# A change to a kernel

A Trainium2 kernel in Tile. Each change is traced through the code before it is run; then its result is given, and at the end why.

## The inputs

From the reference program:

~~~python
D_MODEL = 1024
BATCH = 1
SEQ = 1024
DEPTH = 2
CHUNK = 64
N_A_LAYERS = DEPTH // 2
N_B_LAYERS = DEPTH - N_A_LAYERS
GMLP_BLOCK = 128
GMLP_WIDTH = D_MODEL
GMLP_GROUPS = 8
GMLP_GROUP_DIM = GMLP_WIDTH // GMLP_GROUPS
N_HEADS = 16
HEAD_DIM = D_MODEL // N_HEADS
LEFT_CHUNKS = 8
BAND = (LEFT_CHUNKS + 1) * CHUNK
PAD = LEFT_CHUNKS * CHUNK
REL_CLIP = 128
REL_SIZE = 2 * REL_CLIP + 1
D_FF = ((8 * D_MODEL // 3 + 127) // 128) * 128
CONV_WIDTH = 3
EPS = 1e-6
NEG_INF = -1e30
kernel_name = "hybrid_gmlp_chunkattn_yoco_convffn"
_drawn_inputs = setup_inputs
def setup_inputs(seed: int = 0) -> dict:
    key = jax.random.key(seed)
    ks = jax.random.split(key, 20)
    nrm = lambda k, shape, s: jax.random.normal(k, shape, jnp.float32) * s
    gain = lambda k, shape: 1.0 + nrm(k, shape, 0.02)
    HD = N_HEADS * HEAD_DIM
    return {
        "x": nrm(ks[0], (BATCH, SEQ, D_MODEL), 1.0),
        "a_norm_g": gain(ks[1], (N_A_LAYERS, D_MODEL)),
        "a_w_in": nrm(ks[2], (N_A_LAYERS, D_MODEL, 2 * GMLP_WIDTH), D_MODEL ** -0.5),
        "a_v_norm_g": gain(ks[3], (N_A_LAYERS, GMLP_WIDTH)),
        "a_w_s": nrm(ks[4], (N_A_LAYERS, GMLP_GROUPS, GMLP_BLOCK, GMLP_BLOCK), GMLP_BLOCK ** -0.5),
        "a_b_s": 1.0 + nrm(ks[5], (N_A_LAYERS, GMLP_GROUPS, GMLP_BLOCK), 0.01),
        "a_w_out": nrm(ks[6], (N_A_LAYERS, GMLP_WIDTH, D_MODEL), GMLP_WIDTH ** -0.5),
        "kv_norm_g": gain(ks[7], (D_MODEL,)),
        "w_kv": nrm(ks[8], (D_MODEL, 2 * HD), D_MODEL ** -0.5),
        "b_norm_g": gain(ks[9], (N_B_LAYERS, D_MODEL)),
        "b_w_q": nrm(ks[10], (N_B_LAYERS, D_MODEL, HD), D_MODEL ** -0.5),
        "b_rel_bias": nrm(ks[11], (N_B_LAYERS, N_HEADS, REL_SIZE), 0.5),
        "b_w_o": nrm(ks[12], (N_B_LAYERS, HD, D_MODEL), HD ** -0.5),
        "f_norm_g": gain(ks[13], (DEPTH, D_MODEL)),
        "f_w_in": nrm(ks[14], (DEPTH, D_MODEL, 2 * D_FF), D_MODEL ** -0.5),
        "f_conv_w": nrm(ks[15], (DEPTH, CONV_WIDTH, 2 * D_FF), CONV_WIDTH ** -0.5),
        "f_conv_b": nrm(ks[16], (DEPTH, 2 * D_FF), 0.01),
        "f_w_down": nrm(ks[17], (DEPTH, D_FF, D_MODEL), D_FF ** -0.5),
        "final_norm_g": gain(ks[18], (D_MODEL,)),
    }
def setup_inputs(seed=0):
    import zlib
    import numpy as np
    out = dict(_drawn_inputs(seed))
    spreads = {}
    factors = {'a_norm_g': 2.825,
     'a_v_norm_g': 6.2,
     'a_b_s': 8.0,
     'kv_norm_g': 8.0,
     'b_norm_g': 8.0,
     'f_norm_g': 3.267,
     'f_conv_b': 6.822,
     'final_norm_g': 8.412,
     'b_rel_bias': 3.492}
    for name, (base, spread) in spreads.items():
        noise = np.random.default_rng([zlib.crc32(name.encode()), seed]).standard_normal(out[name].shape)
        drawn = base * np.exp(spread * noise) if base else spread * noise
        out[name] = __import__('jax').numpy.asarray(drawn.astype(out[name].dtype))
    for name, factor in factors.items():
        out[name] = (out[name] * factor).astype(out[name].dtype)
    return out
~~~

## The kernel

This version passes the check below. Parts that the changes do not touch are left out, as marked.

~~~python
from contextlib import ExitStack
from itertools import chain, cycle
import numpy as np
import concourse.bass as bass
import concourse.tile as tile
from concourse import mybir
from concourse._compat import with_exitstack
F32 = mybir.dt.float32
F32R = mybir.dt.float32r
AF = mybir.ActivationFunctionType
ALU = mybir.AluOpType
AX = mybir.AxisListType
PSUM = bass.MemoryType.PSUM
DRAM = bass.MemoryType.DRAM
P = 128
T = 1024
D = 1024
H = 512
KD = D // P
NB = T // P
FF = 2816
NF = FF // P
NP = NF // 2
NH = 16
START = 58
LAG = 2
EPS = 1e-6
NEG = -1e30
C_AG, C_VG, C_KVG, C_BG, C_FG = 0, 8, 16, 24, 32
C_CW = 48
C_CB = C_CW + 2 * 3 * 2 * NF
C_B256 = C_CB + 2 * 2 * NF
C_N = C_B256 + NH
def f32(ap):
    return ap.bitcast(F32)
@with_exitstack
def trunk(ctx: ExitStack, tc: tile.TileContext, x, a_win, a_wv, a_wst, a_bs, a_wout, w_kv, w_q, w_o,
          f_win, f_wdown, bias, cst, consts, fgain, out):
    nc = tc.nc
    V, S, G = nc.vector, nc.scalar, nc.gpsimd
    ctx.enter_context(tc.manual_schedule(engines={mybir.EngineType.PE}))
    clock, pending, inside = [0.0], [], [False]
    behind = {}
    def tick(n=H):
        clock[0] += max(n / 2400, 0.107) + 0.0025
        if inside[0]:
            return
        inside[0] = True
        while pending and pending[0][0] <= clock[0]:
            pending.pop(0)[2]()
        inside[0] = False
    def put_off(us, fn):
        pending.append((clock[0] + us, len(pending), fn))
        pending.sort(key=lambda e: e[0])
    def catch_up():
        while pending:
            pending.pop(0)[2]()
    cp = ctx.enter_context(tc.tile_pool(name="cp", bufs=1))
    yp = ctx.enter_context(tc.tile_pool(name="yp", bufs=16))
    wp = ctx.enter_context(tc.tile_pool(name="wp", bufs=4))
    dp = ctx.enter_context(tc.tile_pool(name="dp", bufs=1, space=DRAM))
    psum = {}
    def open_psum(n, bufs, small=4):
        psum["ctx"], psum["n"] = ExitStack(), n
        psum["a"] = psum["ctx"].enter_context(tc.tile_pool(name="pj", bufs=bufs, space=PSUM, reuse_waits="tile"))
        open_small(small)
    def open_small(bufs=4):
        psum["s"] = psum["ctx"].enter_context(tc.tile_pool(name="sm", bufs=bufs, space=PSUM, reuse_waits="tile"))
    raws = {}
    def open_raw(bufs):
        raws["ctx"] = ExitStack()
        raws["p"] = raws["ctx"].enter_context(tc.tile_pool(name="wr", bufs=bufs, reuse_waits="tile"))
    def new_raw(shape, name="raw"):
        return raws["p"].tile(shape, F32, tag="raw", name=name)
    def open_places():
        psum["ctx"], psum["turn"] = ExitStack(), ExitStack()
        psum["up"], psum["gate"] = [None] * 2, [None] * 2
        for i, ctx, side in ((0, "ctx", "right"), (1, "turn", "left")):
            pool = psum[ctx].enter_context(tc.tile_pool(name=f"pl{i}", bufs=1, space=PSUM, side=side, reuse_waits="tile"))
            for n in ("up", "gate"):
                psum[n][i] = pool.tile([P, T], F32, tag=n, name=n)
        psum["banks"] = cycle([psum["gate"][1][:, hs] for hs in halves])
    def close_psum():
        psum["ctx"].close()
    def psA(name):
        return psum["a"].tile([P, psum["n"]], F32, tag="ps", name=name)
    def psS(name):
        if "banks" in psum:
            return next(psum["banks"])
        return psum["s"].tile([P, H], F32, tag="ps", name=name)
    cc = cp.tile([P, C_N], F32, name="cc")
    ident = cp.tile([P, P], F32, name="ident")
    ones = cp.tile([P, P], F32, name="ones")
    mhalf = cp.tile([P, NB], F32, name="mhalf")
# ... lines 95 to 98 left out
    def col(c):
        return cc[:, c:c + 1]
    def split(hi, lo, src, eng=V):
        behind[S] = S.copy(hi, src)
        return eng.tensor_tensor(lo, src, f32(hi), op=ALU.subtract)
    class Halves:
        def __init__(self, tiles):
            self.tiles = [t.rearrange("p (k c) -> p k c", c=P) for t in tiles]
        def __getitem__(self, i):
            return self.tiles[i[1] // 4][i[0], i[1] % 4, i[2]]
    def new_w():
        return wp.tile([P, H], F32R, tag="whi", name="whi"), wp.tile([P, H], F32R, tag="wlo", name="wlo")
    def load_w(src, gain=None, pool=None, new=None, lo=None):
        raw = new_raw([P, KD, P])
        nc.sync.dma_start(raw, src)
        if gain is not None:
            with tc.issue_after(behind[G].ins):
                G.tensor_tensor(raw, raw, cc[:, gain:gain + KD].unsqueeze(2).broadcast_to([P, KD, P]), op=ALU.mult)
        if pool:
            w = tuple(pool.tile([P, T], F32R, tag=n, name=n).rearrange("p (k c) -> p k c", c=P) for n in ("whi", "wlo"))
            split(*w, raw, lo or V)
            return w
        ws = [(new or new_w)() for _ in range(2)]
        for i in range(2):
            split(*ws[i], raw.rearrange("p k c -> p (k c)")[:, halves[i]], lo if lo and i else V)
        return tuple(Halves(t) for t in zip(*ws))
    def proj(ps, w, xs):
        for _ in products(ps, w, xs, range(KD), KD - 1):
            pass
    def products(ps, w, xs, ks, last):
        wh, wl = w
        n = ps.shape[1]
        for k in ks:
            while xs[k] is None:
                pending.pop(0)[2]()
            nc.tensor.matmul(ps, wh[:, k, :], xs[k][0], start=k == 0, stop=False)
            tick(n)
            yield
            nc.tensor.matmul(ps, wl[:, k, :], xs[k][0], start=False, stop=False)
            tick(n)
            yield
        for k in ks:
            nc.tensor.matmul(ps, wh[:, k, :], xs[k][1], start=False, stop=k == last)
            tick(n)
            yield
    halves = [slice(0, H), slice(H, T)]
    def rstd_of(sums, n, pool):
        v = pool.tile([P, NB], F32, tag="st", name="st")
        r = pool.tile([P, NB], F32, tag="st", name="st")
        behind["mean"] = V.tensor_scalar(v[:, :n], sums, 1.0 / D, EPS, op0=ALU.mult, op1=ALU.add)
        behind[G] = G.tensor_tensor(r[:, :n], v[:, :n], mhalf[:, :n], op=ALU.pow)
        return r
    def spread(r, pool):
        dg = pool.tile([P, 4, P], F32, tag="f", name="dg")
        V.tensor_tensor(dg, ident.unsqueeze(1).broadcast_to([P, 4, P]),
                        r[:, 0:4].unsqueeze(2).broadcast_to([P, 4, P]), op=ALU.mult)
        bc = psS("bc")
        nc.tensor.matmul(bc, ones, dg.rearrange("p a b -> p (a b)"), start=True, stop=True)
        return bc
    accs = [2]
    def square_sum(acc, h, m, pool, cs=slice(0, H), apart=False, eng=(2,)):
        if m < 2:
            acc.append(pool.tile([P, H], F32, tag="acc", name="acc", bufs=accs[0]))
            S.activation(acc[m], h, AF.Square)
            return
        sq = pool.tile([P, H], F32, tag="f", name="sq")
# ... lines 165 to 170 left out
        (G if m in eng else V).tensor_tensor(a, a, sq, op=ALU.add)
        if m == KD - 2 and not (apart and cs.start):
            V.tensor_tensor(a, a, acc[1][:, cs], op=ALU.add)
    def rstd_rows(acc, pool, then, cs=slice(0, H)):
        pt = psS("pm")
        sums = [acc[0][:, cs], *([acc[1][:, cs]] if len(acc) > 2 and cs.start else []), *acc[2:]]
        n = (cs.stop - cs.start) // P
        for k, a in enumerate(sums):
            for i in range(n):
                nc.tensor.matmul(pt[:, i:i + 1], a[:, i * P:(i + 1) * P], ones[:, 0:1], start=k == i == 0,
                                 stop=k == len(sums) - 1, skip_group_check=True)
                tick(0)
        then(rstd_of(pt[:, :n], n, pool))
    def new_y():
        return yp.tile([P, H], F32R, tag="yh", name="yh"), yp.tile([P, H], F32R, tag="yl", name="yl")
    def norm_tile(h, bc, k, gain, pool):
        y = pool.tile([P, H], F32, tag="f", name="y")
        if gain is None:
            V.tensor_tensor(y, h, bc, op=ALU.mult)
        else:
            V.scalar_tensor_tensor(y, h, col(gain + k), bc, op0=ALU.mult, op1=ALU.mult)
        yh, yl = new_y()
        lo = split(yh, yl, y, V if k % 2 else G)
        if k == KD - 1:
            behind[V] = lo
        return yh, yl
    class Row:
        def __init__(self, parts):
            self.parts = parts
        def __getitem__(self, i):
            t = i[1].start // H
            return self.parts[t][i[0], i[1].start - t * H:i[1].stop - t * H]
    def new_h(pool):
        q = {jt: pool.tile([P, 4, H], F32, name="h%d%d" % jt) for jt in ((0, 1), (1, 0), (1, 1), (0, 0))}
        return q, [Row([q[k // 4, t][:, k % 4, :] for t in range(2)]) for k in range(KD)]
    def norm(h, acc, t, gain, ys):
        def scale(r):
            bc = spread(r, npl)
            def tile_k(k):
                ys[t][k] = norm_tile(h[k][:, halves[t]], bc, k, gain, npl)
            for k in range(KD):
                put_off(0.9 * k, lambda k=k: tile_k(k))
        put_off(8.5, lambda: rstd_rows(acc, npl, lambda r: put_off(2.9 if t else 6.0, lambda: scale(r))))
    LEFT = {1: "A11", 2: "A12", 3: "S4", 4: "A22", 5: "S1", 6: "S2", 7: "S3"}
    RIGHT = {1: "B11", 2: "B21", 3: "B22", 4: "T4", 5: "T1", 6: "T2", 7: "T3"}
    tpool, late = {}, []
    def new_x():
        return {n: [None] * 4 for n in ("B12", *RIGHT.values())}
    def new_t():
        return tuple(tpool["p"].tile([P, H], F32R, tag=n, name=n) for n in ("th", "tl"))
    def norm_first(h, acc, gain, X, waits=(4.0, 6.0), lo=None):
        def scale(r):
            bc = spread(r, npl)
            def tile_k(k):
                y = h[k][:, halves[0]]
                V.scalar_tensor_tensor(y, y, col(gain + k), bc, op0=ALU.mult, op1=ALU.mult)
                X["B21" if k >= 4 else "B11"][k % 4] = b = new_y()
                split(*b, y, lo or (V if k % 2 else G))
            for k in range(KD):
                put_off(0.9 * k, lambda k=k: tile_k(k))
        put_off(waits[0], lambda: rstd_rows(acc, npl, lambda r: put_off(waits[1], lambda: scale(r))))
    def norm_second(h, acc, gain, X, wait=3.6):
        def scale(r):
            bc = spread(r, npl)
            def ys_of(k):
                return [[h[i][:, hs] for hs in halves] for i in (k, k + 4)]
            def part(n, k, new, y, eng=V):
                X[n][k] = b = new()
                split(*b, y, eng)
            def row(work, parts):
                for k, fn in enumerate(work):
                    fn(k)
                    if k:
                        parts(k - 1)
                parts(len(work) - 1)
            def scaled(k):
                y = h[k][:, halves[1]]
                V.scalar_tensor_tensor(y, y, col(gain + k), bc, op0=ALU.mult, op1=ALU.mult)
            def t1(k):
                (y11, y12), _ = ys_of(k)
                V.tensor_tensor(y11, y12, y11, op=ALU.subtract)
            def t2(k):
                (y11, y12), (y21, y22) = ys_of(k)
                V.tensor_tensor(y12, y22, y12, op=ALU.subtract)
                V.tensor_tensor(y22, y22, y11, op=ALU.subtract)
                G.tensor_tensor(y21, y21, y22, op=ALU.subtract)
            with tc.manual_schedule(engines={mybir.EngineType.DVE}):
                row([scaled] * KD, lambda k: part("B22" if k >= 4 else "B12", k % 4, new_y if k >= 4 else new_t,
                                                  h[k][:, halves[1]], G if k % 2 else V))
                row([t1] * 4, lambda k: part("T1", k, new_y, ys_of(k)[0][0]))
                row([t2] * 4, lambda k: part("T2", k, new_t, ys_of(k)[1][1]))
            late.extend(lambda k=k: part("T3", k, new_t, ys_of(k)[0][1]) for k in range(4))
            late.extend(lambda k=k: part("T4", k, new_t, ys_of(k)[1][0]) for k in range(4))
        put_off(wait, lambda: rstd_rows(acc, npl, lambda r: put_off(3.2, lambda: scale(r))))
    def product(ps, w, xs, first):
        wh, wl = (a.rearrange("p (k c) -> p k c", c=P) for a in w)
        for k in range(4):
            while xs[k] is None:
                pending.pop(0)[2]()
            nc.tensor.matmul(ps, wh[:, k, :], xs[k][0], start=first and k == 0, stop=False, skip_group_check=True)
            tick()
            nc.tensor.matmul(ps, wl[:, k, :], xs[k][0], start=False, stop=False, skip_group_check=True)
            tick()
        for k in range(4):
            nc.tensor.matmul(ps, wh[:, k, :], xs[k][1], start=False, stop=k == 3, skip_group_check=True)
            tick()
    def block_sum(A, n, new, eng):
        if n not in A:
            a, b, op = {"S1": ("A21", "A22", ALU.add), "S2": ("S1", "A11", ALU.subtract),
                        "S3": ("A11", "A21", ALU.subtract), "S4": ("A12", "S2", ALU.subtract)}[n]
            a, b = block_sum(A, a, new, eng), block_sum(A, b, new, eng)
            A[n] = new()
            eng.tensor_tensor(A[n], a, b, op=op)
        return A[n]
    h_ctx = ExitStack()
    hp = h_ctx.enter_context(tc.tile_pool(name="hp", bufs=1, side="right", reuse_waits="tile"))
    npool_ctx = ExitStack()
    npl = npool_ctx.enter_context(tc.tile_pool(name="npl", bufs=3, side="right", reuse_waits="tile"))
    h_all, h = new_h(hp)
    hsave = [dp.tile([KD, P, T], F32, name=f"hsave{i}") for i in range(3)]
    hx = dp.tile([KD, P, T], F32, name="hx")
    ga = {n: [dp.tile([P, H], F32, name=f"ga{n}{k}") for k in range(4)] for n in RIGHT.values()}
    da = {f"S{i}": dp.tile([P, 4, H], F32, name=f"dA{i}") for i in range(1, 5)}
    open_psum(H, 4)
    open_raw(4)
    X = new_x()
    accs[0] = 3
    a_ctx, v_ctx, u_ctx = ExitStack(), ExitStack(), ExitStack()
    a1 = a_ctx.enter_context(tc.tile_pool(name="a1", bufs=1, reuse_waits="tile"))
    a2 = a_ctx.enter_context(tc.tile_pool(name="a2", bufs=2, reuse_waits="tile"))
    cw = v_ctx.enter_context(tc.tile_pool(name="cw", bufs=7, reuse_waits="tile"))
    a8 = v_ctx.enter_context(tc.tile_pool(name="a8", bufs=8, reuse_waits="tile"))
    ax = v_ctx.enter_context(tc.tile_pool(name="ax", bufs=2, reuse_waits="tile"))
    ws = a1.tile([P, KD, 2 * P], F32R, name="ws")
    bsb = a1.tile([P, KD, P], F32, name="bsb")
    ys = [[None] * KD, [None] * KD]
    rs, rb, vr = [None] * 2, [None] * 2, [None] * 2
    vs = [[h_all[c, t] for c in range(2)] for t in range(2)]
    class Half:
        def __init__(self, t):
            self.t, self.held = t, None
            self.st = a2.tile([P, 4], F32, tag="xst", name="xst")
            self.st2 = a2.tile([P, 4, 2], F32, tag="xst2", name="xst2")
            self.vst = a2.tile([P, 4, 2], F32, tag="vst", name="vst")
            self.vms = a2.tile([P, 4], F32, tag="vms", name="vms")
            self.xs = [[None] * 2 for _ in range(4)]
        def load(self, j):
            t = self.t
            for i in range(4):
                self.xs[i][j] = a8.tile([P, H], F32, tag="x", name="xt")
                behind["x"] = nc.sync.dma_start(self.xs[i][j], x[t * H + i * P:t * H + (i + 1) * P, halves[j]])
        def arrive(self, k, then=None, fill=None):
# ... lines 323 to 333 left out
            xT = (npl if k % 3 == 2 else ax).tile([P, H], F32, tag="f" if k % 3 == 2 else "xT", name="xT")
# ... lines 335 to 337 left out
        def save(self):
            if self.held:
                k, xT = self.held
                nc.sync.dma_start(hx[k, :, halves[self.t]], xT)
                self.held = None
        def squares(self, j, blocks):
            for i in blocks:
                junk = npl.tile([P, H], F32, tag="f", name="sq")
                S.activation(junk, self.xs[i][j], AF.Square, accum_out=self.st2[:, i, j:j + 1])
        def stats(self):
            V.tensor_reduce(self.st, self.st2, axis=AX.X, op=ALU.add)
            rs[self.t] = rstd_of(self.st, 4, npl)
        def spread(self):
            rb[self.t] = a2.tile([P, H], F32, tag="rb", name="rb")
            S.copy(rb[self.t], spread(rs[self.t], npl))
        def gelu(self, c, n, ps):
            S.activation(vs[self.t][c][:, n, :], ps, AF.Gelu_apprx_tanh, scale=rs[self.t][:, n:n + 1])
        def square(self, c, n):
            junk = npl.tile([P, H], F32, tag="f", name="sq")
            S.activation(junk, vs[self.t][c][:, n, :], AF.Square, accum_out=self.vst[:, n, c:c + 1])
        def norm(self):
            V.tensor_reduce(self.vms, self.vst, axis=AX.X, op=ALU.add)
            vr[self.t] = rstd_of(self.vms, 4, npl)
    class Columns:
        def __init__(self, c):
            self.cs, self.w, self.raw = halves[c], [None] * KD, {}
        def load(self, k, raw=None):
            raw = new_raw([P, 2, H]) if raw is None else raw
            nc.sync.dma_start(raw, a_wv[k * P:(k + 2) * P, self.cs].rearrange("(j p) c -> p j c", p=P))
            self.raw[k], self.raw[k + 1] = raw[:, 0, :], raw[:, 1, :]
        def split(self, k, lo=V):
            self.w[k] = new_w() if k == KD - 1 else tuple(cw.tile([P, H], F32R, tag=n, name=n) for n in ("ch", "cl"))
            split(*self.w[k], self.raw[k], lo)
    def by_tile(ps, t, n, c, ks=range(KD)):
        ns = slice(n * P, (n + 1) * P)
        for k in ks:
            (ah, al), (bh, bl) = (y[:, ns] for y in ys[t][k]), cols[c].w[k]
            for i, (a, b) in enumerate(((ah, bh), (ah, bl), (al, bh))):
                nc.tensor.matmul(ps, a, b, start=k == i == 0, stop=k == KD - 1 and i == 2)
                tick()
    def warm(n):
        for _ in range(n):
            nc.tensor.matmul(idle[:, 0:P], ones, ones, start=True, stop=True)
# ... lines 381 to 390 left out
    def multiply(t, k):
        for n in range(4):
            by_tile(pss[t][n], t, n, 0, (k,))
# ... lines 394 to 435 left out
    def load_ws():
        wsf = new_raw([P, KD, P], "wsf")
        with tc.issue_after(behind["x"].ins):
            nc.sync.dma_start(wsf, a_wst)
            nc.sync.dma_start(bsb, a_bs.partition_broadcast(P))
        G.memset(wsf[64:P, :, 0:64], 0.0)
        split(ws[:, :, 0:P], ws[:, :, P:], wsf)
# ... lines 443 to 454 left out
    a3 = u_ctx.enter_context(tc.tile_pool(name="a3", bufs=2, reuse_waits="tile"))
    def spatial(g, t):
        vn = npl.tile([P, H], F32, tag="f", name="vn")
        G.tensor_tensor(vn.rearrange("p (n c) -> p n c", c=P), vs[t][g // 4][:, :, g % 4 * P:(g % 4 + 1) * P],
                        vr[t][:, 0:4].unsqueeze(2).broadcast_to([P, 4, P]), op=ALU.mult)
        vh, vl = (a3.tile([P, H], F32R, tag=n, name=n) for n in ("vh", "vl"))
        split(vh, vl, vn)
        put_off(3.0, lambda: mix(g, t, vh, vl))
    def new_g(name="g"):
        return a3.tile([P, H], F32, tag="g", name=name, bufs=11)
# ... lines 465 to 478 left out
    def out_sums(m):
        rows = [a3.tile([P, T], F32, tag="sr", name="sr") for _ in range(2)]
        for i in range(2):
            nc.sync.dma_start(rows[i], a_wout[m + 4 * i].rearrange("p k c -> p (k c)"))
        A = {f"A{n + 1}{k + 1}": rows[n][:, halves[k]] for n in range(2) for k in range(2)}
        for n in da:
            nc.sync.dma_start(da[n][:, m, :], block_sum(A, n, lambda: a3.tile([P, H], F32, tag="sd", name="sd", bufs=3), G))
    mixed, x_ = {}, {}
    for i, g in enumerate((0, 4, 1, 5, 2, 6, 3, 7)):
# ... lines 488 to 490 left out
        for t in range(2):
# ... lines 492 to 494 left out
            u = a3.tile([P, H], F32, tag="u", name="u")
# ... lines 496 to 498 left out
        if g < 4:
            B = {}
# ... lines 501 to 511 left out
    def out_a(after):
        psum["ctx"], psum["turn"] = ExitStack(), ExitStack()
        bank = {}
        for b, ctx, side in (("b", "ctx", "right"), ("a", "turn", "left")):
            pool = psum[ctx].enter_context(tc.tile_pool(name=f"po{b}", bufs=1, space=PSUM, side=side, reuse_waits="tile"))
            bank[b] = [pool.tile([P, H], F32, tag=f"o{i}", name="ops") for i in range(4)]
        with tc.tile_pool(name="dxa", bufs=4, reuse_waits="tile") as dx, \
                tc.tile_pool(name="dua", bufs=2, side="right", reuse_waits="tile") as du:
# ... lines 520 to 523 left out
            places = cycle([new_raw] * 4 + [lambda shape: dx.tile(shape, F32, tag="raw", name="raw")] * 4)
# ... lines 525 to 555 left out
            def whole(p, m, ps):
                (h11, h12), (h21, h22) = ([h[i][:, hs] for hs in halves] for i in (m, m + 4))
                if p == 1:
                    s1[m] = du.tile([P, H], F32, tag="s1", name="s1", bufs=4)
                    order[S] = S.copy(s1[m], ps)
                    return
                if p in (6, 7):
                    u = du.tile([P, H], F32, tag="u", name="u")
# ... lines 564 to 594 left out
    def ffn(l, X):
        gs = {n: dp.tile([P, NP, H], F32, name=f"g{n}{l}") for n in RIGHT.values()}
        ds = {f"S{i}": dp.tile([P, NP, H], F32, name=f"dS{i}{l}") for i in range(1, 5)}
# ... lines 598 to 600 left out
        tpool["p"] = left.enter_context(tc.tile_pool(name=f"tp{l}", bufs=12, reuse_waits="tile"))
        f = {"a": left.enter_context(tc.tile_pool(name=f"fa{l}", bufs=4, reuse_waits="tile"))}
# ... lines 603 to 605 left out
        def open_right():
            catch_up()
            npool_ctx.close()
            f["S"] = right.enter_context(tc.tile_pool(name=f"fS{l}", bufs=4, side="right", reuse_waits="tile"))
# ... lines 610 to 620 left out
        def load(j):
            raw = [new_raw([P, KD, P]) for _ in range(2)]
            for i in range(2):
                behind["load"] = nc.sync.dma_start(raw[i], f_win[l, i * NF + j])
            flat = [r.rearrange("p k c -> p (k c)") for r in raw]
            blocks[j] = {f"A{i + 1}{k + 1}": flat[i][:, halves[k]] for i in range(2) for k in range(2)}
        def make():
# ... lines 628 to 638 left out
            src = block_sum(blocks[j], p if x else LEFT[p], lambda: f["S"].tile([P, H], F32, tag="S", name="S"), V)
# ... lines 640 to 642 left out
        def keep(ps):
            s = next(rings["s"])
            behind["s"] = S.copy(s, ps)
            return s
        def conv(j, part):
            src, c = state[j]["ps"][part], part * NF + j
            cw = C_CW + (l * 3) * 2 * NF + c
            state[j]["a"][part] = a = f["a"].tile([P, T], F32, tag="a", name="a")
            S.activation(a, src, AF.Identity, bias=col(C_CB + l * 2 * NF + c), scale=col(cw + 2 * 2 * NF))
            for d in (1, 2):
                V.scalar_tensor_tensor(a[:, d:], src[:, :T - d], col(cw + (2 - d) * 2 * NF), a[:, d:],
                                       op0=ALU.mult, op1=ALU.add)
        def gated(j):
# ... lines 656 to 662 left out
            B = {"B11": b11, "B21": b21, "B22": b22}
# ... lines 664 to 668 left out
        def down_sums(q):
            rows = [next(rings["d"]) for _ in range(2)]
            with tc.issue_after(behind["load"].ins):
                for i in range(2):
                    nc.sync.dma_start(rows[i], f_wdown[l, (2 * q + i) * P:(2 * q + i + 1) * P, :])
            A = {f"A{n + 1}{k + 1}": rows[k][:, halves[n]] for n in range(2) for k in range(2)}
            for n in ds:
                nc.sync.dma_start(ds[n][:, q, :], block_sum(A, n, lambda: next(rings["ds"]), G))
# ... lines 677 to 721 left out
    def down(l, gs, ds, hold, after):
        wd = f_wdown[l].rearrange("(q e p) c -> p q e c", e=2, p=P)
        with tc.tile_pool(name=f"dx{l}", bufs=4, reuse_waits="tile") as dx, \
                tc.tile_pool(name=f"du{l}", bufs=2, side="right", reuse_waits="tile") as du, ExitStack() as entry:
# ... lines 726 to 730 left out
            def load(p, q):
                n = min(2, NP - q)
                g, d = (dx.tile([P, 2, H], F32, tag="raw", name="raw") if (sets[0] % 4 >= 2) != (sets[0] >= 20) else new_raw([P, 2, H])
                        for _ in range(2))
                sets[0] += 1
                src = {1: wd[:, q:q + n, 0, halves[0]], 2: wd[:, q:q + n, 1, halves[0]],
                       4: wd[:, q:q + n, 1, halves[1]]}
                with tc.issue_after(behind["down"].ins) if sets[0] > 1 else ExitStack():
                    nc.sync.dma_start(d[:, :n, :], src[p] if p in src else ds[LEFT[p]][:, q:q + n, :])
                    behind["down"] = nc.sync.dma_start(g[:, :n, :], gs[RIGHT[p]][:, q:q + n, :])
                for i in range(n):
                    raw[p, q + i] = d[:, i, :], g[:, i, :]
            def make():
# ... lines 744 to 748 left out
                if l and len(ready) == len(steps) - 1:
                    w = tuple(du.tile([P, H], F32R, tag=n, name=n, bufs=1) for n in ("wlh", "wll"))
# ... lines 751 to 759 left out
            def whole(p, m, ps, cs=slice(0, H), sums=None):
                (h11, h12), (h21, h22) = ([h[i][:, hs] for hs in halves] for i in (m, m + 4))
                if p == 1:
                    s1[m] = du.tile([P, H], F32, tag="s1", name="s1", bufs=4)
                    S.copy(s1[m], ps)
                    return
                if p in (6, 7):
                    u = du.tile([P, H], F32, tag="u", name="u")
# ... lines 768 to 789 left out
                def tiles(m, todo, cs=slice(0, H)):
                    ps, ms = bank[b][m], slice(m * P, (m + 1) * P)
                    for k in todo:
                        q = steps[k][1]
                        (wh, wl), (xh, xl) = ready[k]
                        for i, (w, x) in enumerate(((wh, xh), (wl, xh), (wh, xl))):
                            nc.tensor.matmul(ps[:, cs], w[:, ms], x[:, cs], start=q == i == 0 and p in (1, 6, 5, 4),
                                             stop=q == NP - 1 and i == 2, skip_group_check=True)
                            tick(cs.stop - cs.start)
                    return ps
# ... lines 800 to 821 left out
    def open_h(l):
        nonlocal h_ctx, h_all, h
        h_ctx = ExitStack()
        hp = h_ctx.enter_context(tc.tile_pool(name="hb", bufs=1, side="right", reuse_waits="tile"))
        h_all, h = new_h(hp)
        open_n(l)
    def open_n(l):
        nonlocal npool_ctx, npl
        npool_ctx = ExitStack()
        npl = npool_ctx.enter_context(tc.tile_pool(name=f"nd{l}", bufs=3, side="right", reuse_waits="tile"))
    ys = [[None] * KD, [None] * KD]
# ... lines 833 to 838 left out
    osave = dp.tile([2, KD, P, T], F32, name="osave")
    dens = [[[dp.tile([2, H], F32, name=f"{n}{p}{t}") for n in ("den", "rden")] for t in range(2)] for p in range(KD - 1)]
    rows = [(slice(0, 64), slice(64, P)), (slice(64, P), slice(0, 64))]
    def weights(p, what, pool=None):
        return load_w(w_q[p] if what == "q" else w_kv[p + (KD if what == "v" else 0)],
                      C_BG if what == "q" else C_KVG, pool)
    bt_ctx, b0_ctx = ExitStack(), ExitStack()
    bt = bt_ctx.enter_context(tc.tile_pool(name="bt", bufs=2, reuse_waits="tile"))
    b0 = b0_ctx.enter_context(tc.tile_pool(name="b0", bufs=1, reuse_waits="tile"))
    QE, QS, KM, KS = ([b0.tile([P, T], F32R, name=f"{n}0")] for n in ("qe", "qs", "km", "ks"))
    def constant_rows(c, places):
        oth = rows[c][1]
        for tl, off in ((QE[c], P), (KM[c], P + T)):
            for hs in halves:
                e = places()
                nc.sync.dma_start(e[oth], consts[oth, off + hs.start:off + hs.stop])
                S.copy(tl[oth, hs], e[oth])
    parts = {}
    def operand(p, what, w, t):
        hs = halves[t]
        if t == 0:
            if what == "v":
                parts[p, what] = [b1.tile([P, NB, 64], F32R, tag=f"v{n}", name=f"v{n}") for n in ("hi", "lo")]
            else:
                parts[p, what] = [bt.tile([P, T], F32R, tag=f"t{n}", name=f"t{n}") for n in ("hi", "lo")]
        hi, lo = parts[p, what]
# ... lines 865 to 875 left out
        else:
            vT = b2.tile([P, H], F32, tag="vT", name="vT")
            S.copy(vT, ps)
            put_off(1.2, lambda: transpose_v(vT, t, hi, lo))
    def stage(hd, cs):
        p, c = divmod(hd, 2)
        own, oth = rows[c]
        q, k = parts[p, "q"], parts[p, "k"]
        G.memset(f32(QE[c][own.stop % P:own.stop % P + 1, cs]), 0.0)
        for dst, src in ((KM[c][own], k[0]), (QE[c][own], q[0]), (QS[c][own], q[0]), (QS[c][oth], q[1]),
                         (KS[c][own], k[1]), (KS[c][oth], k[0])):
            nc.sync.dma_start(f32(dst[:, cs]), f32(src[own, cs]))
    def first(what, t):
        for _ in operand(0, what, None, t):
            pass
    wv_ctx = ExitStack()
    wv = wv_ctx.enter_context(tc.tile_pool(name="wv", bufs=1, reuse_waits="tile"))
    w2 = {what: weights(0, what, wv if what == "v" else None) for what in "qkv"}
    ps2, psv = psA("qk"), psA("v")
    ps2 = {("q", 0): ps2[:, 0:H], ("k", 0): ps2[:, H:T], ("v", 0): psv[:, 0:H], ("v", 1): psv[:, H:T]}
    for what in "qkv":
        proj(ps2[what, 0], w2[what], ys[0])
    constant_rows(0, lambda: wv.tile([P, H], F32, tag="e", name="e", bufs=4))
    first("q", 0)
    first("k", 0)
    stage(0, halves[0])
    proj(psv[:, H:T], w2["v"], ys[1])
    for what in "qk":
        ps2[what, 1] = psS("qk")
        proj(ps2[what, 1], w2[what], ys[1])
        first(what, 1)
    stage(0, halves[1])
    wv_ctx.close()
    catch_up()
# ... lines 910 to 914 left out
    LAST = KD - 1
    os_ = [[None] * KD, [None] * KD]
    def psO(name):
        return psum["a"].tile([P, H], F32, tag="po", name=name)
    def psP(name):
        return psum["a"].tile([P, H], F32, tag="pr", name=name)
    def load_o(k, t):
        os_[t][k] = oh, ol = new_y()
        nc.sync.dma_start(f32(oh), osave[0, k, :, halves[t]])
        behind["o"] = nc.sync.dma_start(f32(ol), osave[1, k, :, halves[t]])
    hr = []
    with tc.tile_pool(name="b1", bufs=1, reuse_waits="tile") as b1, \
            tc.tile_pool(name="b2", bufs=2, reuse_waits="tile") as b2, \
            tc.tile_pool(name="b3", bufs=3, reuse_waits="tile") as b3:
        for place, n in ((QE, "qe"), (QS, "qs"), (KM, "km"), (KS, "ks")):
            place.append(b1.tile([P, T], F32R, name=f"{n}1"))
        VH, VL = ([b1.tile([P, NB, P], F32R, name=f"{n}{c}") for c in range(2)] for n in ("vh", "vl"))
        constant_rows(1, lambda: b2.tile([P, H], F32, tag="o", name="e"))
# ... lines 933 to 936 left out
        def heads():
            order = [(p, what) for p in range(1, KD) for what in ("q", "k", "v")]
            w = weights(*order[0])
            for n, (p, what) in enumerate(order):
                nw = weights(*order[n + 1]) if n + 1 < len(order) else None
                for t in range(2):
                    yield from operand(p, what, w, t)
                w = nw
        def transpose_v(vT, t, hi, lo):
            pt = psS("vtr")
            for i in range(4):
                nc.tensor.transpose(pt[:, i * P:(i + 1) * P], vT[:, i * P:(i + 1) * P], ident)
            ns = slice(t * 4, t * 4 + 4)
            ptv = pt.rearrange("p (n c) -> p n c", c=P)
            for c, vh, vl in ((0, VH[0][:, ns, 0:64], VL[0][:, ns, 0:64]), (1, hi[:, ns, :], lo[:, ns, :])):
                src = ptv[:, :, rows[c][0]]
                S.copy(vh, src)
                V.tensor_tensor(vl, src, f32(vh), op=ALU.subtract)
        def stage_v(p):
            for dst, src in zip((VH[1], VL[1]), parts[p, "v"]):
                nc.sync.dma_start(f32(dst[:, :, 64:P]), f32(src))
        class Max:
            def __init__(self, hd):
                self.hd, self.c = hd, hd % 2
                self.bt = b2.tile([P, 512], F32, tag="bias", name="bias")
                nc.sync.dma_start(self.bt, bias[hd])
                self.ma = b2.tile([P, NB], F32, tag="ma", name="ma")
                self.mb = b2.tile([P, NB], F32, tag="mb", name="mb")
            def block(self, b):
                c, bt, ma, mb = self.c, self.bt, self.ma, self.mb
                q = QE[c][:, b * P:(b + 1) * P]
                n2 = 1 if b == 0 else 2
                k0 = max(b - 4, 0)
                ps = psS("mx")[:, 0:n2 * P]
                nc.tensor.matmul(ps, q, KM[c][:, (b + 1 - n2) * P:(b + 1) * P], start=True, stop=True)
                tick(ps.shape[1])
                junk = b1.tile([P, 2 * P], F32, tag="junk", name="junk")
                V.tensor_tensor_reduce(junk[:, :n2 * P], ps, bt[:, 512 - n2 * P:512], 1.0, -3e38, op0=ALU.add, op1=ALU.max,
                                       accum_out=mb[:, b:b + 1])
                if b >= 2:
                    ps = psS("mx")[:, 0:(b - 1 - k0) * P]
                    nc.tensor.matmul(ps, q, KM[c][:, k0 * P:(b - 1) * P], start=True, stop=True)
                    tick(ps.shape[1])
                    V.reduce_max(ma[:, b:b + 1], ps, axis=AX.X)
                if b == NB - 1:
                    V.scalar_tensor_tensor(mb[:, 2:], ma[:, 2:], col(C_B256 + self.hd), mb[:, 2:], op0=ALU.add, op1=ALU.max)
            def row(self):
                row = 64 if self.c == 0 else 0
                ps = psS("mr")
                nc.tensor.transpose(ps[0:NB, 0:P], self.mb, ident)
                tick(0)
                mr = b2.tile([NB, P], F32R, tag="mr", name="mr")
                S.copy(mr, ps[0:NB, 0:P])
                behind["row"] = nc.sync.dma_start(f32(QE[self.c][row:row + 1, :]), f32(mr))
        marks = [None] * 3
        class Head:
            def __init__(self, hd, bt, done):
                self.hd, self.c, self.bt, self.done = hd, hd % 2, bt, done
                self.po = [None, None]
                self.p = {}
            def score(self, kb):
                c, bt = self.c, self.bt
                nq = min(5, NB - kb)
                n2 = min(2, nq)
                ks = slice(kb * P, (kb + 1) * P)
                q0 = kb * P
                pf = b3.tile([P, 5 * P], F32, tag="p", name="p")
                n2 *= P
                n = nq * P
                def product(a, b):
                    ps = psS("st")[:, :b - a]
                    cols = slice(q0 + a, q0 + b)
                    nc.tensor.matmul(ps, KM[c][:, ks], QE[c][:, cols], start=True, stop=False)
                    tick(b - a)
                    nc.tensor.matmul(ps, KS[c][:, ks], QS[c][:, cols], start=False, stop=True)
                    tick(b - a)
                    return ps
                near = product(0, n if nq <= 4 else n2)
                marks[0] = V.tensor_tensor(pf[:, :n2], near[:, :n2], bt[:, :n2], op=ALU.add)
                S.activation(pf[:, :n2], pf[:, :n2], AF.Exp)
                if nq > 2:
                    far = near[:, n2:] if nq <= 4 else product(n2, n)
                    S.activation(pf[:, n2:n], far, AF.Exp, bias=col(C_B256 + self.hd))
                ph = b3.tile([P, 5 * P], F32R, tag="ph", name="ph")
                pl = b3.tile([P, 5 * P], F32R, tag="pl", name="pl")
                marks[1] = S.copy(ph[:, :n], pf[:, :n])
                marks[2] = G.tensor_tensor(pl[:, :n], pf[:, :n], f32(ph[:, :n]), op=ALU.subtract)
                self.p[kb] = (ph, pl)
# ... lines 1025 to 1044 left out
        class Pair:
            def __init__(self, p):
                self.p = p
                self.o, self.den = [None, None], [None, None]
            def done(self, c, t, po):
                own, oth = rows[c]
                if c == 0:
                    self.o[t] = b2.tile([P, H], F32, tag="o", name="o")
                    self.den[t] = b2.tile([P, H], F32, tag="den", name="den")
                p = self.p
                if p < LAST:
                    row = slice(oth.start, oth.start + 1)
                    S.copy(self.den[t][row], po[row])
# ... lines 1058 to 1064 left out
                if p == LAST:
                    os_[t][p] = oh, ol = new_y()
                else:
                    oh, ol = (b1.tile([P, H], F32R, tag=n, name=n) for n in ("oh", "ol"))
                def piece(i):
                    cs = slice(i * P, (i + 1) * P)
                    with tc.issue_after(marks[0].ins):
                        V.reciprocal(den[:, cs], den[:, cs])
                    V.tensor_tensor(o[:, cs], o[:, cs], den[:, cs], op=ALU.mult)
                    if i == 3:
                        split(oh, ol, o)
                def turned():
                    with tc.issue_after(marks[0].ins):
                        V.reciprocal(few, few)
                    s, r = dens[p][t]
                    nc.sync.dma_start(r.rearrange("c (p a) -> p c a", a=4), few.rearrange("p (c a) -> p c a", c=2))
                    for i in range(2):
                        nc.sync.dma_start(den[rows[i][0]], r[i].partition_broadcast(64))
                    put_off(waits[1], scale)
                def scale():
                    with tc.issue_after(marks[0].ins):
                        V.tensor_tensor(o, o, den, op=ALU.mult)
                    split(oh, ol, o)
                    put_off(2.5 if p < LAST - 1 else 0, store)
                def store():
                    nc.sync.dma_start(osave[0, p, :, halves[t]], f32(oh))
                    nc.sync.dma_start(osave[1, p, :, halves[t]], f32(ol))
                    if p == LAST - 1 and t == 0:
                        load_o(p, 0)
                if p == LAST:
                    for i in range(4):
                        put_off(0, lambda i=i: piece(i))
                    return
                waits = (9.0, 9.0) if p < LAST - 1 else (6.0, 6.0)
                few = b2.tile([P, 8], F32, tag="few", name="few")
                nc.sync.dma_start(few.rearrange("p (c a) -> p c a", c=2), dens[p][t][0].rearrange("c (p a) -> p c a", a=4))
                put_off(waits[0], turned)
        for t in range(2):
            first("v", t)
        catch_up()
        close_psum()
        open_psum(H, 2)
        stage(1, halves[0])
        mx = Max(0)
        for b in range(NB):
            put_off(4.0 + 0.8 * b, lambda b=b: mx.block(b))
# ... lines 1111 to 1116 left out
        def output(todo):
            for m, load, bank in todo:
                w = load()
                ps = bank("wo")
                yield from products(ps, w, os_[0], range(LAST), None)
                outs.append((m, w, ps))
        outs, head, waiting, ws = [], None, [], {}
        loads = [0, 2, 8, 10, 11, 12]
        mid, end = {2: (1,), 3: (3,), 4: (5,), 5: (7,)}, {1: (0,), 2: (2,), 3: (4,), 4: (6,)}
        for s in range(NH * NB):
# ... lines 1127 to 1138 left out
            if p == LAST:
# ... lines 1140 to 1145 left out
                if s - LAST * 2 * NB in loads:
                    m = loads.index(s - LAST * 2 * NB)
                    with ExitStack() as after:
                        for ins in marks:
                            after.enter_context(tc.issue_after(ins.ins))
                        ws[m] = load_w(w_o[m]) if m < 2 else load_w(w_o[m], new=new_y, lo=G)
            if s == NH * NB - 6:
                for i2 in range(4):
                    place = f32(bt.tile([P, T], F32R, tag=("thi", "tlo")[i2 % 2], name="hr"))
                    for j in range(2):
                        hr.append(place[:, halves[j]])
                        with tc.issue_after(behind["row"].ins):
                            nc.sync.dma_start(hr[-1], hsave[1][2 * i2 + j, :, halves[0]])
            head.score(i)
            waiting.append((head, i))
            if i == 0 and hd + 1 < NH:
                stage(hd + 1, halves[1])
            if i == 6 and hd + 2 < NH:
                stage(hd + 2, halves[0])
            if i == (LAG if p < LAST else 5) and c == 0:
                stage_v(p)
            for _ in range(n // 2):
                next(fill, None)
            if hd + 1 < NH:
                if i == 1:
                    mx = Max(hd + 1)
                for b in mid.get(i, ()):
                    mx.block(b)
                if i == (6 if p < LAST - 1 else 5):
                    put_off(0.5 if p < LAST - 1 else 2.0, mx.row)
            if len(waiting) > LAG:
                h0, b = waiting.pop(0)
                h0.value(b)
            for _ in range(n - n // 2):
                next(fill, None)
            if mx:
                for b in end.get(i, ()):
                    mx.block(b)
        for _ in fill:
            pass
# ... lines 1186 to 1195 left out
    X = new_x()
    with tc.tile_pool(name="wo", bufs=KD - 2, reuse_waits="tile") as wop:
        ws = [w for _, w, _ in outs] + [load_w(w_o[m], pool=wop) for m in range(6, KD)]
        for t in range(2):
            acc = []
            for m in range(KD):
                if t == 0 and m < len(outs):
                    ps = outs[m][2]
                    for _ in products(ps, ws[m], os_[0], [LAST], LAST):
                        pass
                    if m == 5:
                        for k in range(LAST):
                            load_o(k, 1)
                        ws[2:6] = [load_w(w_o[i], pool=wop, lo=G) for i in range(2, 6)]
                        for k in range(KD):
                            nc.sync.dma_start(h[k][:, halves[1]], hsave[1][k, :, halves[1]])
                else:
                    ps = psP("wo")
                    proj(ps, ws[m], os_[t])
                V.tensor_tensor(h[m][:, halves[t]], ps, h[m][:, halves[1]] if t else hr[m], op=ALU.add)
                nc.sync.dma_start(hsave[2][m, :, halves[t]], h[m][:, halves[t]])
                square_sum(acc, h[m][:, halves[t]], m, npl)
            (norm_second if t else norm_first)(h, acc, C_FG + KD, X)
    bt_ctx.close()
    raws["ctx"].close()
    close_psum()
    fg = []
    def back(n, i, j):
        ps = psS("fin")
        c0 = n * H + i * P
        for k in range(4):
            nc.tensor.transpose(ps[:, k * P:(k + 1) * P], h[4 * j + k][:, c0:c0 + P], ident)
            tick(0)
        return ps
    def store(n, i, j, o, queue=nc.sync):
        queue.dma_start(out[n * H + i * P:n * H + (i + 1) * P, halves[j]], o)
    def new_o():
        return yp.tile([P, H], F32, tag="yh", name="o")
    gained = []
    def final(n, acc, cs=slice(0, H)):
        if not fg:
            for j in range(2):
                fg.append(yp.tile([P, H], F32, tag="yl", name="fg"))
                nc.scalar.dma_start(fg[j], fgain[halves[j]].partition_broadcast(P))
        i0, blocks = cs.start // P, range(cs.start // P, cs.stop // P)
        def rows(r, i, j):
            ps, o = back(n, i, j), new_o()
            with tc.issue_after(behind["h"].ins):
                V.scalar_tensor_tensor(o, ps, r[:, i - i0:i - i0 + 1], fg[j], op0=ALU.mult, op1=ALU.mult)
            store(n, i, j, o)
        def gain(i):
            ps = back(1, i, 1)
            gained.append(new_o())
            V.tensor_tensor(gained[i], ps, fg[1], op=ALU.mult)
        def scaled(r):
            for i in blocks:
                S.mul(gained[i], gained[i], r[:, i - i0:i - i0 + 1])
                store(1, i, 1, gained[i], nc.scalar if i0 else nc.sync)
                put_off(4.0, lambda i=i: rows(r, i, 0))
# ... lines 1255 to 1268 left out
def _pack(w):
    return w.reshape(KD, P, -1, P).transpose(2, 1, 0, 3)
def _cols(v):
    return v.reshape(-1, P).T
# ... lines 1273 to 1285 left out
def _bias(rb):
    i, j = np.arange(P)[:, None], np.arange(2 * P)[None, :]
    clip = lambda d: np.clip(d, -128, 128) + 128
    return np.concatenate([rb[:, clip(j - i)], rb[:, clip(i + P - j)]], axis=2)
# ... lines 1290 to 1313 left out
def kernel(**inputs):
# ... lines 1315 to 1318 left out
    for name, a in arrays_of(inputs).items():
        a = np.ascontiguousarray(a)
        arrays[f"in_{name}"] = a
        args.append(nc.dram_tensor(f"in_{name}", a.shape, mybir.dt.from_np(a.dtype), kind="ExternalInput").ap())
    args.append(nc.dram_tensor("out_0", (T, D), F32, kind="ExternalOutput").ap())
# ... lines 1324 to 1328 left out
~~~

## The check

Each version is built for the chip and then run in the instruction-level simulator with its race detector on. The run must end, and the outputs must be finite and agree with the reference within bounds. A version can fail by a data race, a semaphore race, a deadlock, NaN or inf, wrong values, a read of memory that it has not written, or a refusal by the build. The simulator fills memory that was never written with NaN and refuses most reads of bytes that still belong to an earlier tile. Tile gives a tile its slot at its first write; tiles of one tag take their slots in the order in which the code first writes them, while other ready work may be reordered; a deadlock over slots is found when the kernel is built.

## Change 1, to the kernel above

~~~diff
--- before.py
+++ after.py
@@ -210,7 +210,7 @@
                 ys[t][k] = norm_tile(h[k][:, halves[t]], bc, k, gain, npl)
             for k in range(KD):
                 put_off(0.9 * k, lambda k=k: tile_k(k))
-        put_off(8.5, lambda: rstd_rows(acc, npl, lambda r: put_off(2.9 if t else 6.0, lambda: scale(r))))
+        put_off(9.0 if t else 8.5, lambda: rstd_rows(acc, npl, lambda r: put_off(2.9 if t else 6.0, lambda: scale(r))))
     LEFT = {1: "A11", 2: "A12", 3: "S4", 4: "A22", 5: "S1", 6: "S2", 7: "S3"}
     RIGHT = {1: "B11", 2: "B21", 3: "B22", 4: "T4", 5: "T1", 6: "T2", 7: "T3"}
     tpool, late = {}, []
@@ -899,11 +899,18 @@
     first("q", 0)
     first("k", 0)
     stage(0, halves[0])
-    proj(psv[:, H:T], w2["v"], ys[1])
-    for what in "qk":
-        ps2[what, 1] = psS("qk")
-        proj(ps2[what, 1], w2[what], ys[1])
-        first(what, 1)
+    ps2["q", 1], ps2["k", 1] = psS("qk"), psS("qk")
+    for k in range(KD + 1):
+        while k < KD and ys[1][k] is None:
+            pending.pop(0)[2]()
+        for what in "vq":
+            wh, wl = w2[what]
+            for w, j, x in [(wh, k, 0), (wl, k, 0)] * (k < KD) + [(wh, k - 1, 1)] * (k > 0):
+                nc.tensor.matmul(ps2[what, 1], w[:, j, :], ys[1][j][x], start=w is wh and j == x == 0, stop=k == KD)
+                tick()
+    first("q", 1)
+    proj(ps2["k", 1], w2["k"], ys[1])
+    first("k", 1)
     stage(0, halves[1])
     wv_ctx.close()
     catch_up()
@@ -918,8 +925,8 @@
         return psum["a"].tile([P, H], F32, tag="po", name=name)
     def psP(name):
         return psum["a"].tile([P, H], F32, tag="pr", name=name)
-    def load_o(k, t):
-        os_[t][k] = oh, ol = new_y()
+    def load_o(k, t, pool=None):
+        os_[t][k] = oh, ol = tuple(pool.tile([P, H], F32R, tag=n, name=n, bufs=KD) for n in ("oh", "ol")) if pool else new_y()
         nc.sync.dma_start(f32(oh), osave[0, k, :, halves[t]])
         behind["o"] = nc.sync.dma_start(f32(ol), osave[1, k, :, halves[t]])
     hr = []
@@ -959,7 +966,7 @@
             def __init__(self, hd):
                 self.hd, self.c = hd, hd % 2
                 self.bt = b2.tile([P, 512], F32, tag="bias", name="bias")
-                nc.sync.dma_start(self.bt, bias[hd])
+                behind["bias"] = nc.sync.dma_start(self.bt, bias[hd])
                 self.ma = b2.tile([P, NB], F32, tag="ma", name="ma")
                 self.mb = b2.tile([P, NB], F32, tag="mb", name="mb")
             def block(self, b):
@@ -1062,9 +1069,10 @@
                 if c == 0:
                     return
                 o, den = self.o[t], self.den[t]
-                if p == LAST:
+                stays = t == 0 and p >= LAST - 1
+                if p == LAST and t == 0:
                     os_[t][p] = oh, ol = new_y()
-                else:
+                elif not stays:
                     oh, ol = (b1.tile([P, H], F32R, tag=n, name=n) for n in ("oh", "ol"))
                 def piece(i):
                     cs = slice(i * P, (i + 1) * P)
@@ -1073,6 +1081,8 @@
                     V.tensor_tensor(o[:, cs], o[:, cs], den[:, cs], op=ALU.mult)
                     if i == 3:
                         split(oh, ol, o)
+                        if t:
+                            store()
                 def turned():
                     with tc.issue_after(marks[0].ins):
                         V.reciprocal(few, few)
@@ -1084,13 +1094,15 @@
                 def scale():
                     with tc.issue_after(marks[0].ins):
                         V.tensor_tensor(o, o, den, op=ALU.mult)
+                    if stays:
+                        os_[t][p] = new_y()
+                        split(*os_[t][p], o)
+                        return
                     split(oh, ol, o)
                     put_off(2.5 if p < LAST - 1 else 0, store)
                 def store():
                     nc.sync.dma_start(osave[0, p, :, halves[t]], f32(oh))
                     nc.sync.dma_start(osave[1, p, :, halves[t]], f32(ol))
-                    if p == LAST - 1 and t == 0:
-                        load_o(p, 0)
                 if p == LAST:
                     for i in range(4):
                         put_off(0, lambda i=i: piece(i))
@@ -1159,7 +1171,9 @@
             head.score(i)
             waiting.append((head, i))
             if i == 0 and hd + 1 < NH:
-                stage(hd + 1, halves[1])
+                mx = Max(hd + 1)
+                with tc.issue_after(behind["bias"].ins):
+                    stage(hd + 1, halves[1])
             if i == 6 and hd + 2 < NH:
                 stage(hd + 2, halves[0])
             if i == (LAG if p < LAST else 5) and c == 0:
@@ -1167,8 +1181,6 @@
             for _ in range(n // 2):
                 next(fill, None)
             if hd + 1 < NH:
-                if i == 1:
-                    mx = Max(hd + 1)
                 for b in mid.get(i, ()):
                     mx.block(b)
                 if i == (6 if p < LAST - 1 else 5):
@@ -1194,8 +1206,10 @@
     b0_ctx.close()
     open_h("b")
     X = new_x()
-    with tc.tile_pool(name="wo", bufs=KD - 2, reuse_waits="tile") as wop:
+    with tc.tile_pool(name="wo", bufs=2, reuse_waits="tile") as wop:
         ws = [w for _, w, _ in outs] + [load_w(w_o[m], pool=wop) for m in range(6, KD)]
+        for k in range(KD):
+            load_o(k, 1, wop)
         for t in range(2):
             acc = []
             for m in range(KD):
@@ -1204,9 +1218,6 @@
                     for _ in products(ps, ws[m], os_[0], [LAST], LAST):
                         pass
                     if m == 5:
-                        for k in range(LAST):
-                            load_o(k, 1)
-                        ws[2:6] = [load_w(w_o[i], pool=wop, lo=G) for i in range(2, 6)]
                         for k in range(KD):
                             nc.sync.dma_start(h[k][:, halves[1]], hsave[1][k, :, halves[1]])
                 else:
~~~

### Trace

1. The diff, in order.
- `norm`: for t=1 the delay becomes 9.0 instead of 8.5.
- Projections: `ps2["q", 1]` and `ps2["k", 1]` are both made up front. The v and q groups on `ys[1]` are interleaved by k, and the k group follows.
- `load_o`: takes an optional pool, with tags `oh`/`ol` and bufs=KD.
- `Max`: the bias DMA is recorded in `behind["bias"]`.
- `done`: a `stays` flag; pair 6 t=0 is split straight into `new_y()`; pair 7 t=1 uses b1 `oh`/`ol` and is stored; the `load_o(p, 0)` in `store` is gone.
- Main loop: `Max(hd + 1)` moves from i=1 to i=0, and `stage` is queued behind its DMA.
- `wo` pool: bufs 6 becomes 2, `os_[1]` is loaded into it, and the reload of `ws[2:6]` is gone.

2. Interleaved groups, by hand.
- k=0: `(wh,0,0)` and `(wl,0,0)`. `start=w is wh and j == x == 0` is true for the first only.
- k=1: `(wh,1,0)`, `(wl,1,0)`, `(wh,0,1)`. For the last, j == x is 0 == 1, so start is false.
- k=4: `(wh,4,0)`, `(wl,4,0)`, `(wh,3,1)`.
- k=8: only `(wh,7,1)`, with stop true.

That makes 8·2+8 = 24 products per group, the same set as `products`, with one start and one stop.

3. Does one group's start clear the other's bits? v accumulates in `psv[:, H:T]`, the second 2 KiB bank of a 4 KiB tile. q is a [P,512] fp32 tile from the small pool, a full bank. By the Trainium skill's PSUM page, `first_mm` clears only the bank holding the output. The `pm` and `bc` matmuls that can fall in between have their own tiles. No bits are crossed.

4. Can the early `psS` calls starve the norm's `pm` and `bc`? A slot is taken at first write, so `ps2["k", 1]` holds nothing until its own `proj`. q holds one slot, and one `pm` and one `bc` may be live beside it: three, against a default of four (`open_small(bufs=4)`). The bank total also closes if psA has two tiles of two banks: 4+4 = 8. The `open_psum` call that sets this is left out. If the `banks` cycle were still in the dict, `psS` would hand out its cycle tiles, which belong to the earlier places. No printed line shows it active.

5. Can a matmul read a `ys[1][k]` that is None? `while k < KD and ys[1][k] is None: pending.pop(0)[2]()` runs before k's products, and the lo term uses k-1, already present. `w2["q"]` is a pair of `Halves` and `w2["v"]` a pair of rearranged tiles; both accept `[:, j, :]`.

6. The loop rebinds `x`, the parameter of `trunk`, besides `w`, `j`, `k`. Who reads `x` later? The printed reader is `Half.load`, in the first layer and already traced. `tiles` binds its own `x`. `make` tests `x` in `p if x else LEFT[p]`; its binding lines are left out, but a truth test on the input AP would make no sense there. No printed later reader is hit.

7. `first("q", 1)` comes after the q stop and before the k projection, as before. `stage(0, halves[1])` follows both. The `tick` calls preserve pending work. The 0.5 µs delay moves only when instructions are traced; step 5's pop covers it.

8. `Max(hd + 1)` at i=0. Tag `bias` has two slots: Head hd holds one, and hd-1's had its last read in `score(7)` of hd-1, already traced. The new DMA waits on that V add, which waits on matmuls and stages issued earlier. Stage DMAs behind it on SP therefore wait on nothing later, so there is no cycle. `G.memset` in `stage` is on another engine and takes no edge. `behind["bias"]` is set in the constructor just above.

9. Does the rebind catch late users of `mx`? `put_off(4.0 + 0.8 * b, lambda b=b: mx.block(b))` binds late. Head 0's score needs the row built from all eight blocks of Max(0); the lines between are left out, but the passing order must have emitted them before `head.score(0)`, and the rebind sits after that score. `put_off(..., mx.row)` is a bound method of the old object. `mid` and `end` have no key 0, so block 0 still comes at i=1. Head hd's creation is ahead of `score`, so it still gets the old `bt`.

10. `done`, case by case.
- p<6, or p=6 with t=1: b1 `oh`/`ol`, as before.
- p=6, t=0: `stays`, `oh` is unbound, but `scale` returns before using it, after filling `os_[0][6]`. `products` pops pending while an entry is None.
- p=7, t=0: `new_y`; `piece(3)` splits, `if t` is false.
- p=7, t=1: split, then `store()` to `osave[.,7]`. Index 7 is inside KD=8, and `store` is defined before any piece is run.

11. Could `os_[0][6]` wait for ever for a `yp` slot? Sixteen slots are held by `ys` until pair 7's projections end. The old `load_o(p, 0)` asked at nearly the same point. The new copy keeps `o` (b2, two slots) until a slot frees. Pair 7 needs an `o` slot in `done(0, ...)`, after values that need pair 7's v, hence after the last `ys[0]` reads in PE order. The wait points backwards only.

12. `yp` count later: `os_[0]` 8 plus `ws[2:6]` 4·2 = 8, sixteen. `norm_first` takes 8 when `os_[0]` is dead after t=0; `ws[2:6]` lives to t=1, m=5: sixteen again. `norm_second` takes B22 4 and T1 4 after all t=1 projections have been traced. `ws[0:2]` fill the four `wp` slots, as before.

13. `wo` space per partition: before, 6·2·4 KiB = 48 KiB; now 2·2·4 + 8·2·2 = 48 KiB. Weights 6 and 7 use both slots of `whi`/`wlo`; the eight `oh`/`ol` pairs fill eight slots, none rotated. With the reload gone, `ws[2:6]` is read at t=1 from `new_y` tiles nothing has overwritten.

14. Is `osave[.,7]` stored before `load_o(7, 1, wop)` is traced? The final pieces are put off by 0, and the flush lies in left-out lines. Those same pieces already touched b2's `o` and `den`, whose pool ends before `wo` opens, so the passing code likely ran them by then; `store()` is now inside `piece(3)`. Tile then orders the DRAM read behind the write by completion, which the Trainium skill's DMA page demands of dependent DMAs.

15. The removed `load_o(k, 1)` at m=5 gave those tiles to `yp`; `proj(ps, ws[m], os_[t])` now finds all eight in `wop`, including 7. `behind["o"]` has no printed reader.

16. Weighing: no fault was met. The riskiest new access is the read of `osave[.,7]`, closed by `if t: store()` in `piece`, with those pieces likely run before b2 ends. Next come the slot waits of step 11. The forecast is that the version passes.

Verdict before the run: it passes the check (chance of passing: 83 in 100).

### Result

The version passed the check. It also gave the right result on a Trainium2 chip.

## Why change 1 passed

A near version deadlocked:

~~~text
DeadlockException: Deadlock detected!
Tile yh_14058 (needed by I-14069, InstTensorCopy from kernel.py::102) is waiting for a slot of tag 'yh' (without tag= or offset=, a tile's tag is its name) of pool 'yp' (bufs=16); all of that tag's slots are held by yh_13583, yh_13587, yh_13591, yh_13595, yh_13599, yh_13603, yh_13617, yh_13777, yh_13779, yh_13835, yh_13837, yh_13884, yh_13886, yh_13920, yh_13922, yh_13968.
Tile wo_14217 (needed by I-14218, InstMatmult from kernel.py::134) is waiting for a slot of tag 'pr' of pool 'pj' (bufs=2); all of that tag's slots are held by wo_13626, wo_13767.
[cut]
~~~

From that version to this one (the hunks that bear on the fault; 2 others are left out):

~~~diff
--- before.py
+++ after.py
@@ -927,5 +927,5 @@
         return psum["a"].tile([P, H], F32, tag="pr", name=name)
     def load_o(k, t, pool=None):
-        os_[t][k] = oh, ol = tuple(pool.tile([P, H], F32R, tag=n, name=n, bufs=LAST) for n in ("oh", "ol")) if pool else new_y()
+        os_[t][k] = oh, ol = tuple(pool.tile([P, H], F32R, tag=n, name=n, bufs=KD) for n in ("oh", "ol")) if pool else new_y()
         nc.sync.dma_start(f32(oh), osave[0, k, :, halves[t]])
         behind["o"] = nc.sync.dma_start(f32(ol), osave[1, k, :, halves[t]])
@@ -1070,6 +1070,6 @@
                     return
                 o, den = self.o[t], self.den[t]
-                stays = p == LAST or p == LAST - 1 and t == 0
-                if p == LAST:
+                stays = t == 0 and p >= LAST - 1
+                if p == LAST and t == 0:
                     os_[t][p] = oh, ol = new_y()
                 elif not stays:
@@ -1082,4 +1082,6 @@
                     if i == 3:
                         split(oh, ol, o)
+                        if t:
+                            store()
                 def turned():
                     with tc.issue_after(marks[0].ins):
@@ -1207,5 +1209,5 @@
     with tc.tile_pool(name="wo", bufs=2, reuse_waits="tile") as wop:
         ws = [w for _, w, _ in outs] + [load_w(w_o[m], pool=wop) for m in range(6, KD)]
-        for k in range(LAST):
+        for k in range(KD):
             load_o(k, 1, wop)
         for t in range(2):
~~~

The tightest place is the 16 slots of `yp` at the end of attention. `os_[0]` takes 8, and the four weights loaded with `new=new_y` (`ws[2:6]`) take 8. Nothing is left for a seventeenth.

In the near version `if p == LAST:` called `new_y()` for t=1 too. Its message shows 16 `yh` tiles held and `yh_14058` wanted by an `InstTensorCopy`. The id spacing fits eight `os_[0]` tiles plus eight weight halves, so `yh_14058` is likely `os_[1][7]`, written by the copy in `split`.

The `os_[0]` slots come free only after the t=0 products. There `wo_14217` waits for a `pr` bank behind `wo_13626` and `wo_13767`. Those banks are emptied by the add into `h[m]`. That write likely needs room still held by the attention pools, whose `o` the blocked copy must read. The message is cut, so this last link is inferred.

Here `if p == LAST and t == 0:` sends t=1 to the `oh`/`ol` tiles of `b1`, `if t: store()` saves them, and `load_o(k, 1, wop)` over `range(KD)` reads them back with `bufs=KD`. `yp` stays at 16. The slot rule comes from the stated Tile behaviour and the message; the count comes from the code. Two more hunks of this step are not printed, so what they change cannot be checked here; the printed part of the message names only the `yh` slots and the `pr` banks.

The trace in hindsight. Step 12 decided it: 8 + 4·2 = 16 `yp` slots, with steps 10 and 15 placing `os_[1][7]` outside `yp`. Recounted, step 13 holds (16 + 32 = 48 KiB against 48 before), and so does step 2 (24 products, one start). 

Step 12 did not say that one more tile would close a cycle through the `pr` banks; the near run shows that.

Steps 4, 6, 9, 11 and 14 leaned on left-out lines: the `open_psum` call, `make`, the code before the first score, the projections of pair 7, and the flush of the put-off pieces. The build settles that the slots resolve, and the simulator pass settles for that checker that `osave[.,7]` is written before it is read. The chip's right result is a separate report.

To carry over. When a change keeps a result resident instead of storing and reloading it, count every live tile of that tag at the first write of the new one, and check whether freeing a slot needs matmuls whose PSUM banks wait on that same write.
